# A change to a kernel

A Trainium2 kernel in raw Bass. Each change is traced through the code before it is run; then its result is given, and at the end why.

## The inputs

From the reference program:

~~~python
D_MODEL = 1024
BATCH = 1
SEQ = 256
DEPTH = 2
CONV_WIDTH = D_MODEL // 2
CONV_K = 3
N_HEADS = 8
QK_NOPE_DIM = 64
QK_ROPE_DIM = 32
V_HEAD_DIM = 64
QK_HEAD_DIM = QK_NOPE_DIM + QK_ROPE_DIM
Q_LORA_RANK = 256
KV_LORA_RANK = 128
ROPE_THETA = 10000.0
Q_BLOCK = 128
N_BRANCHES = 2
IN_COLS = 3 * CONV_WIDTH + Q_LORA_RANK + KV_LORA_RANK + QK_ROPE_DIM + N_BRANCHES * D_MODEL
N_EXPERTS = 16
N_GROUPS = 4
EXPERTS_PER_GROUP = N_EXPERTS // N_GROUPS
TOP_K = 2
D_EXPERT = 256
D_SHARED = 256
EPS = 1e-6
kernel_name = "hybrid_conv_mla_grouped_moe_adaln_encoder"
_drawn_inputs = setup_inputs
def setup_inputs(seed: int = 0) -> dict:
    key = jax.random.key(seed)
    ks = jax.random.split(key, 32)
    f32 = jnp.float32
    def nrm(k, shape, fan_in, mult=1.0):
        return jax.random.normal(k, shape, f32) * (mult * fan_in ** -0.5)
    def gain(k, shape):
        return 1.0 + 0.02 * jax.random.normal(k, shape, f32)
    x = jax.random.normal(ks[0], (BATCH, SEQ, D_MODEL), f32)
    c = jax.random.normal(ks[1], (BATCH, D_MODEL), f32)
    offset = jax.random.randint(ks[2], (BATCH, 1), 0, SEQ, dtype=jnp.int32)
    positions = jnp.broadcast_to(jnp.arange(SEQ, dtype=jnp.int32)[None, :], (BATCH, SEQ)) + offset
    L = DEPTH
    return {
        'x': x,
        'c': c,
        'positions': positions,
        'w_ada': nrm(ks[3], (L, D_MODEL, 6 * D_MODEL), D_MODEL, 0.5),
        'b_ada': 0.01 * jax.random.normal(ks[4], (L, 6 * D_MODEL), f32),
        'g_mix': gain(ks[5], (L, D_MODEL)),
        'g_ffn': gain(ks[6], (L, D_MODEL)),
        'w_in': nrm(ks[7], (L, D_MODEL, IN_COLS), D_MODEL),
        'conv_w': nrm(ks[8], (L, CONV_K, CONV_WIDTH), CONV_K),
        'g_q_a': gain(ks[9], (L, Q_LORA_RANK)),
        'w_uq': nrm(ks[10], (L, Q_LORA_RANK, N_HEADS * QK_HEAD_DIM), Q_LORA_RANK),
        'g_kv_a': gain(ks[11], (L, KV_LORA_RANK)),
        'w_ukv': nrm(ks[12], (L, KV_LORA_RANK, N_HEADS * (QK_NOPE_DIM + V_HEAD_DIM)), KV_LORA_RANK),
        'g_qn': gain(ks[13], (L, QK_HEAD_DIM)),
        'g_kn': gain(ks[14], (L, QK_HEAD_DIM)),
        'w_conv_out': nrm(ks[15], (L, CONV_WIDTH, D_MODEL), CONV_WIDTH),
        'w_attn_out': nrm(ks[16], (L, N_HEADS * V_HEAD_DIM, D_MODEL), N_HEADS * V_HEAD_DIM),
        'w_o': nrm(ks[17], (L, D_MODEL, D_MODEL), D_MODEL),
        'w_router': nrm(ks[18], (D_MODEL, N_EXPERTS), D_MODEL),
        'b_router': 0.01 * jax.random.normal(ks[19], (N_EXPERTS,), f32),
        'w_e_gate': nrm(ks[20], (L, N_EXPERTS, D_MODEL, D_EXPERT), D_MODEL),
        'w_e_up': nrm(ks[21], (L, N_EXPERTS, D_MODEL, D_EXPERT), D_MODEL),
        'w_e_down': nrm(ks[22], (L, N_EXPERTS, D_EXPERT, D_MODEL), D_EXPERT),
        'w_s_gate': nrm(ks[23], (L, D_MODEL, D_SHARED), D_MODEL),
        'w_s_up': nrm(ks[24], (L, D_MODEL, D_SHARED), D_MODEL),
        'w_s_down': nrm(ks[25], (L, D_SHARED, D_MODEL), D_SHARED),
    }
def setup_inputs(seed=0):
    import zlib
    import numpy as np
    out = dict(_drawn_inputs(seed))
    spreads = {}
    factors = {'g_q_a': 8.0, 'g_kv_a': 5.121, 'g_qn': 8.0, 'g_kn': 8.0}
    for name, (base, spread) in spreads.items():
        noise = np.random.default_rng([zlib.crc32(name.encode()), seed]).standard_normal(out[name].shape)
        drawn = base * np.exp(spread * noise) if base else spread * noise
        out[name] = __import__('jax').numpy.asarray(drawn.astype(out[name].dtype))
    for name, factor in factors.items():
        out[name] = (out[name] * factor).astype(out[name].dtype)
    return out
~~~

## The kernel

This version passes the check below. Parts that the changes do not touch are left out, as marked.

~~~python
from contextlib import ExitStack
import numpy as np
import concourse.bass as bass
from concourse import mybir
from concourse.alu_op_type import AluOpType as ALU
ACT = mybir.ActivationFunctionType
AX = mybir.AxisListType
F32 = mybir.dt.float32
BF16 = mybir.dt.bfloat16
I32 = mybir.dt.int32
F32R = mybir.dt.float32r
P = 128
EPS = 1e-6
ROPE_THETA = 10000.0
BANK = 512
SLOTS = 64
HIGH_BITS = -4096
CHUNK = 4096
RING = 5
class Signal:
    def __init__(self, sem, per_layer=1):
        self.sem, self.per_layer = sem, per_layer
    def __call__(self, layer, n=1):
        return self.sem, layer * self.per_layer + n
def trunk(nc, x, c, positions, w_ada, b_ada, g_mix, g_ffn, w_in, conv_w, g_q_a, w_uq, g_kv_a, w_ukv,
          g_qn, g_kn, w_conv_out, w_attn_out, w_o, w_router, b_router, w_e_gate, w_e_up, w_e_down,
          w_s_gate, w_s_up, w_s_down, out):
    _, S, D = x.shape
    L = w_in.shape[0]
    CW = w_conv_out.shape[1]
    QR, KR = w_uq.shape[1], w_ukv.shape[1]
    E, F = w_e_gate.shape[1], w_e_gate.shape[3]
    DH = g_qn.shape[1]
    NH = w_uq.shape[2] // DH
    VD = w_attn_out.shape[1] // NH
    ND = w_ukv.shape[2] // NH - VD
    RD = DH - ND
    HALF = RD // 2
    GRP = 4
    EPG = E // GRP
    T = S // P
    C = D // P
    NB = CW // P
    LAT = QR + KR + RD
    QB = QR // P
    PAIRS = E // 2
    GROUPS = S // SLOTS
    EXTRAS = 8
    assert 2 * S // SLOTS <= EXTRAS
    STEPS = PAIRS + 1
    ITERS = EXTRAS // 2 - 1
    SCALE = DH ** -0.5
    FC = F // P
    UNITS = 22
    GATHERED_FIRST = 10
    TURN_BANKS = (5, 6, 7, 6)
    F_LOADED = 6 * 16
    assert (S, D, CW, QR, KR, F, E, NH, DH, VD) == (256, 1024, 512, 256, 128, 256, 16, 8, 96, 64)
    o_cb, o_cc, o_cx = 0, CW, 2 * CW
    o_lat = 3 * CW
    o_ga = o_lat + LAT
    o_gb = o_ga + D
    with ExitStack() as ctx:
        def sb(name, shape, dt=F32):
            return ctx.enter_context(nc.sbuf_tensor(name, shape, dt))
        def signal(name, per_layer=1):
            return Signal(ctx.enter_context(nc.semaphore(name)), per_layer)
        ring = sb("ring", [P, RING, CHUNK])
        w_lat = sb("w_lat", [P, QB * NH * DH + NH * (ND + VD)])
        uq_sb = w_lat[:, 0:QB * NH * DH].rearrange("p (k n) -> p k n", k=QB)
        ukv_sb = w_lat[:, QB * NH * DH:]
        sdown_sb = sb("sdown_sb", [P, FC, D])
        router_sb = sb("router_sb", [P, C, E])
        x_sb = sb("x_sb", [P, T, D])
        gate_rows = sb("gate_rows", [P, 2, D])
        ada_row = sb("ada_row", [P, BANK])
        ada_bias = sb("ada_bias", [P, 2, BANK])
        mod_cols = sb("mod_cols", [P, 2, 3, 2 * C])
        gain = sb("gain", [P, 2, 2, C])
        ident = sb("ident", [P, P])
        tri = sb("tri", [P, P], BF16)
        ones = sb("ones", [P, P], BF16)
        ones_f = sb("ones_f", [P, 32])
        slot_id = sb("slot_id", [P, SLOTS])
        count_up = sb("count_up", [P, E + 1])
        lower = sb("lower", [P, GRP, EPG])
        b_router_sb = sb("b_router_sb", [P, E])
        head_gain = sb("head_gain", [P, L, 2, DH])
        NPRM = 2 * C + QB + 1 + 3 * NB
        cols = sb("cols", [P, L * NPRM])
        c_act = sb("c_act", [P, C, 32])
        c_tmp = sb("c_tmp", [P, 2, C])
        cos_sin = sb("cos_sin", [P, T, 2, HALF])
        freq = sb("freq", [P, HALF])
        pos_i = sb("pos_i", [P, T], I32)
        pos_f = sb("pos_f", [P, T])
        sumsq = sb("sumsq", [P, T, 2])
        mean_sq = sb("mean_sq", [P, 2 * NH])
        rstd = sb("rstd", [P, 2 * NH])
        minus_half = sb("minus_half", [P, 2 * NH])
        top = sb("top", [P, 2, T])
        bias_m = sb("bias_m", [P, 2, T])
        denom = sb("denom", [P, 2, T])
        r_small = sb("r_small", [P, 12, T * E])
# ... lines 105 to 120 left out
        def over(name, start, shape):
            nc.sbuf_base = start
            t = nc.alloc_sbuf_tensor(name, shape, F32R)
            nc.sbuf_base = work_end
            return t
        def work_address(a):
            return work_end - 4 * (17928 - a)
        def part(a, *shape):
            n = int(np.prod(shape))
            names = "abcd"[:len(shape)]
            v = work[:, a:a + n]
            if len(shape) == 1:
                return v
            return v.rearrange(f"p ({' '.join(names)}) -> p {' '.join(names)}",
                               **{k: s for k, s in zip(names, shape)})
# ... lines 136 to 155 left out
        angle = part(11784, 3, T, 2, HALF)
        rows = part(13832, P)
        c_rows = part(14200, P)[0:C, :]
        ids_i = part(14000, SLOTS).bitcast(I32)
        count_i = part(14100, E + 1).bitcast(I32)
        onehot = over("onehot", work_address(2048), [P, T, E, SLOTS])
        weighted = part(4096, T, E, SLOTS)
        combT = over("combT", work_address(6144), [P, PAIRS, S])
        y = w_lat[:, 0:D]
        y_masked = w_lat[:, D:2 * D]
        y_high = over("y_high", work_address(4096), [P, D])
        y_low = over("y_low", work_address(4096 + D), [P, D])
        combT_weighted = w_lat[:, 0:PAIRS * S].rearrange("p (j s) -> p j s", j=PAIRS)
        hE = part(8192, C, E, SLOTS)
        e_tanh = part(16384, 2, F)
        e_act = part(16896, 2, F)
        s_tanh = part(16384, FC, S)
        s_act = w_lat[:, 2 * D:2 * D + FC * S].rearrange("p (c s) -> p c s", c=FC)
        aT = part(17408, FC, P)
        router_out = part(17664, S)
        x_masked = part(8192, T, D)
        x_low = over("x_low", work_address(0), [P, T, D])
        x_high = over("x_high", hT_end - 4 * C * S, [P, T, D])
        listing = part(2048, 2048)
        NF = E * (GROUPS - 1)
        LEAD = 32
        flags = listing[:, 0:NF]
        run_sums = [listing[:, 64 + k * 96:64 + k * 96 + LEAD + NF] for k in range(2)]
        match = listing[:, 256:256 + EXTRAS * NF].rearrange("p (k e g) -> p k e g", k=EXTRAS, e=E)
        is_expert = listing[:, 640:640 + EXTRAS * E].rearrange("p (k e) -> p k e", k=EXTRAS)
        scratch_e = listing[:, 768:768 + EXTRAS * E].rearrange("p (k e) -> p k e", k=EXTRAS)
        is_group = listing[:, 896:896 + EXTRAS * (GROUPS - 1)].rearrange("p (k g) -> p k g", k=EXTRAS)
        group_of = listing[:, 928:928 + EXTRAS]
        expert_f = listing[:, 936:936 + EXTRAS]
        onehot_x = over("onehot_x", work_address(2048 + 1024), [P, T, 2, SLOTS])
        combT_weighted_x = listing[:, 1792:1792 + S]
        weighted_x = listing[:, 1280:1536].rearrange("p (t e s) -> p t e s", t=T, e=2)
        psum = ctx.enter_context(nc.psum_tensor("psum", [P, 8, BANK], F32))
        slot_loaded = [signal(f"slot{i}_loaded") for i in range(RING)]
        x_loaded = signal("x_loaded")
        c_loaded = signal("c_loaded")
        c_psum = signal("c_column_in_psum")
        params_loaded = signal("params_loaded")
        bias_loaded = [signal(f"ada_bias{i}_loaded") for i in range(2)]
        latw_loaded = signal("latw_loaded")
        sdown_loaded = signal("sdown_loaded")
        out_stored = signal("out_stored")
        consts = signal("consts_ready")
        vconsts = signal("vector_consts_ready")
        cols_psum = signal("param_columns_in_psum")
        cols_ready = signal("param_columns_ready")
        c_tanh = signal("c_tanh_ready")
        c_ready = signal("c_act_ready")
        angles_ready = signal("angles_ready")
        rope_ready = signal("cos_sin_ready")
        dve = signal("vector_step_done")
        pool = signal("pool_step_done")
        ada_products_done = signal("ada_products_done", 4)
        ada_scaled = signal("ada_rows_scaled", 8)
        ada_in_psum = signal("ada_in_psum", 2)
        ada_row_ready = signal("ada_row_ready")
        ada_turned = signal("ada_turned")
        mod_ready = signal("mod_columns_ready")
        gate_ready = signal("gate_row_ready", 2)
        gain_ready = signal("gain_ready", 2)
        x_squares = signal("x_squares_ready", 2)
        ms_ready = signal("mean_squares_ready", 5)
        rstd_ready = signal("rstd_ready", 5)
        xn_ready = signal("x_normed", 2 * T)
        xnT_ready = signal("x_turned", 8)
        hT_act = signal("hT_blocks_by_scalar", 4)
        hT_dve = signal("hT_blocks_by_vector", 4)
        lat_psum = signal("latents_in_psum", T)
        lat_squares = signal("latent_squares_ready", T)
        lat_ready = signal("latents_normed", T)
        latT_psum = signal("latents_turned", T)
        latT_ready = signal("latT_ready", T)
        up_psum = signal("up_projections_in_psum", 2 * T)
        qkv_copied = signal("qkv_copied", 2 * T)
        qk_squares = signal("qk_squares_ready", T)
        qk_ready = signal("qk_normed_rotated", T)
        unit_psum = signal("unit_in_psum", UNITS)
        cc_ready = signal("cc_copied", 2)
        u_ready = signal("u_ready", 2)
        conv_ready = signal("conv_gated", 2)
        ya_ready = signal("ya_copied", 4)
        ga_tanh = signal("gate_a_tanh", 4)
        ga_used = signal("gate_a_used", 4)
        gb_tanh = signal("gate_b_tanh", 4)
        qkT_psum = signal("qk_turned", NH)
        qkT_ready = signal("qkT_ready", NH)
        scores_psum = signal("scores_in_psum", NH)
        bias_ready = signal("score_bias_ready", NH)
        exp_done = signal("exp_done", NH)
        probs_ready = signal("probs_ready", NH)
        pT_psum = signal("probs_turned", NH)
        pT_ready = signal("probsT_ready", NH)
        pv_psum = signal("pv_in_psum", NH)
        oT_ready = signal("oT_pair_ready", NH // 2)
        yb_gated = signal("gated_yb_ready", 4)
        merged_ready = signal("merged_ready", 4)
        mix_psum = signal("mixer_out_in_psum", 2 * T)
        mix_added = signal("mixer_added", T)
        router_psum = signal("router_in_psum")
# ... lines 260 to 326 left out
        def chunk(key, pieces, freed_by):
            number[key] = len(chunks)
            chunks.append((pieces, freed_by))
        def ada_chunks(s, parts=range(4)):
            w = w_ada[s // 3, :, (s % 3) * 4 * BANK:(s % 3 + 1) * 4 * BANK].rearrange("(c p) n -> p c n", p=P)
            for i in parts:
                chunk(("ada", s, i), [(2, 0, 0, w[:, 2 * i:2 * i + 2, :])],
                      ada_scaled(s // 3, 4 * (s % 3) - 3 + i) if s % 3 else ada_products_done(s // 3, i + 1))
        def in_chunk(l, key, a, n, freed_by):
            chunk((key, l), [(C, 0, 0, w_in[l, :, a:a + n].rearrange("(c p) n -> p c n", p=P))], freed_by)
        def expert_rows(w, l, i, k, a, n):
            if i < PAIRS:
                return w[l, 2 * i + k, a:a + n].rearrange("(c p) n -> p c n", p=P)
            return lambda experts: w[l, bass.ds(experts[k], 1), a:a + n].rearrange("e (c p) n -> p (e c) n", p=P)
        ada_chunks(0)
        for l in range(L):
# ... lines 343 to 357 left out
            for i in range(2):
                chunk((f"wo{i}", l), [(C, 0, 0, w_o[l, :, i * BANK:(i + 1) * BANK].rearrange("(c p) n -> p c n", p=P))],
                      mix_psum(l, 2 + 2 * i))
            if l + 1 < L:
                ada_chunks(3 * l + 3)
# ... lines 363 to 376 left out
        def slot(key, k):
            return ring[:, number[key] % RING, :].rearrange("p (k n) -> p k n", k=k)
        def loaded(key):
            n = number[key]
            return slot_loaded[n % RING].sem, 16 * len(pieces_before(n))
        def pieces_before(n):
            return [q for i in range(n % RING, n + 1, RING) for q in chunks[i][0]]
        PRM = {}
# ... lines 385 to 389 left out
        NROWS = at
        def col(name, l, i, n=1):
            return cols[:, PRM[name, l] + i:PRM[name, l] + i + n]
# ... lines 393 to 396 left out
        def _(sp):
            sp.wait_ge(c_loaded.sem, 16)
            def listed_expert(k):
                return sp.value_load(extra_expert[0:1, bass.ds(k, 1)], min_val=0, max_val=E - 1)
# ... lines 401 to 422 left out
            experts = None
            for n, (pieces, _) in enumerate(chunks):
                for l in range(L):
                    if n == number["gu", l, PAIRS, 0]:
# ... lines 427 to 461 left out
            def link(ins):
                step[0] += 1
                ins.then_inc(pool.sem, 1)
                gp.wait_ge(pool.sem, step[0])
# ... lines 466 to 477 left out
            def power(l, n, width):
                gp.wait_ge(*ms_ready(l, n))
                gp.tensor_tensor(rstd[:, 0:width], mean_sq[:, 0:width], minus_half[:, 0:width], ALU.pow) \
                    .then_inc(rstd_ready.sem, 1)
                gp.wait_ge(*rstd_ready(l, n))
            def gates(l, which):
                gp.wait_ge(*ada_row_ready(0, 3 * l + 2 + which))
                if l:
                    gp.wait_ge(*(mix_added if which == 0 else moe_added)(l - 1, T))
                first = 0 if which == 0 else 2
                for j in range(2):
                    q = 32 * (first + j)
                    ins = gp.partition_broadcast(gate_rows[:, which, j * BANK:(j + 1) * BANK], ada_row[q:q + 1, :], P)
                    if j == 0:
                        link(ins)
                ins.then_inc(gate_ready.sem, 1)
                gp.wait_ge(*gate_ready(l, which + 1))
# ... lines 495 to 503 left out
        def _(act):
            def load_bias(s):
                if s >= 2:
                    act.wait_ge(*ada_row_ready(0, s - 1))
                for j in range(4):
                    a = ((s % 3) * 4 + j) * BANK
                    act.dma_start(ada_bias[32 * j:32 * j + 32, s % 2, :],
                                  b_ada[s // 3, a:a + BANK].partition_broadcast(32)) \
                        .then_inc(bias_loaded[s % 2].sem, 16)
# ... lines 513 to 532 left out
            def mod_columns(s, bank):
                act.wait_ge(*ada_turned(0, s + 1))
                src = psum[:, bank, :].rearrange("p (b j r) -> p j b r", b=4, r=32)[:, :, :, 0]
                nc.scalar.activation(mod_cols[:, (s // 3) % 2, s % 3, :].rearrange("p (j b) -> p j b", b=4), src,
                                     ACT.Identity).then_inc(mod_ready.sem, 1)
                if s + 2 < 3 * L:
                    load_bias(s + 2)
            def square_x(l, which):
                if not which and not l:
                    act.wait_ge(x_loaded.sem, 16)
                for t in range(T):
                    if which:
                        act.wait_ge(*mix_added(l, t + 1))
                    elif l:
                        act.wait_ge(*moe_added(l - 1, t + 1))
                    ins = nc.scalar.activation(x_squared[:, t, :], x_sb[:, t, :], ACT.Square, accum_out=sumsq[:, t, 0:1])
                ins.then_inc(x_squares.sem, 1)
            def modulate_half(l, which):
                act.wait_ge(*gain_ready(l, which + 1))
                for b in range(2):
                    act.wait_ge(*xnT_ready(l, 4 * which + b + 1))
                    for k in range(2):
                        q = 2 * b + k
                        ins = nc.scalar.activation(hT[:, q, :], psum[:, 3 + b, k * S:(k + 1) * S], ACT.Identity,
                                                   bias=sh_of(l, which)[:, q:q + 1],
                                                   scale=gain[:, l % 2, which, q:q + 1])
                    ins.then_inc(hT_act.sem, 1)
# ... lines 560 to 565 left out
            for l in range(L):
# ... lines 567 to 575 left out
                def copy_cc(j):
                    act.wait_ge(*unit_psum(l, 2 * j + 1))
                    nc.scalar.activation(cc_tmp[:, j, :], psum[:, 0, :], ACT.Identity).then_inc(cc_ready.sem, 1)
# ... lines 579 to 586 left out
                copy_cc(1)
                for n, (t, what, bank) in enumerate(((0, "q", 2), (0, "kv", 4), (1, "q", 6), (1, "kv", 2))):
                    act.wait_ge(*up_psum(l, n + 1))
                    if what == "q":
# ... lines 591 to 599 left out
                def square_qk(t):
                    act.wait_ge(*qkv_copied(l, 2 * t + 2))
                    act.wait_ge(*lat_ready(l, t + 1))
                    if t:
                        act.wait_ge(*ms_ready(l, 3))
                    nc.scalar.activation(sq[:, :, :], qk[:, t].rearrange("p a h d -> p (a h) d"), ACT.Square) \
                        .then_inc(qk_squares.sem, 1)
                def copy_ya(j):
                    act.wait_ge(*unit_psum(l, 7 + j))
                    nc.scalar.activation(merged[:, 2 * j:2 * j + 2, :].rearrange("p c s -> p (c s)"),
                                         psum[:, j % 2, :], ACT.Identity, scale=0.5).then_inc(ya_ready.sem, 1)
                def tanh_unit(n):
                    act.wait_ge(*unit_psum(l, n + 1))
                    if n < 14:
                        j = n - 10
                        if j >= 2:
                            act.wait_ge(*ga_used(l, j - 1))
                        nc.scalar.activation(tanh_a[:, j % 2, :], psum[:, n % 2, :], ACT.Tanh, scale=0.5) \
                            .then_inc(ga_tanh.sem, 1)
                    else:
                        j = n - 14
                        nc.scalar.activation(tanh_b[:, 2 * j:2 * j + 2, :].rearrange("p c s -> p (c s)"),
                                             psum[:, n % 2, :], ACT.Tanh, scale=0.5).then_inc(gb_tanh.sem, 1)
# ... lines 623 to 629 left out
                def copy_qkT(h):
                    act.wait_ge(*qkT_psum(l, h + 1))
                    if h >= 2:
                        act.wait_ge(*scores_psum(l, h - 1))
                    nc.scalar.activation(qkT[0:DH, h % 2].rearrange("p a s -> p (a s)"), psum[0:DH, 2, :],
                                         ACT.Identity).then_inc(qkT_ready.sem, 1)
# ... lines 636 to 674 left out
                def modulate_gathered(n, bank):
                    half, q = divmod(n, C)
                    act.wait_ge(*gather_psum(l, n + 1))
                    nc.scalar.activation(hE[:, q, half * 8:half * 8 + 8, :].rearrange("p e s -> p (e s)"),
                                         psum[:, bank, :], ACT.Identity, bias=sh_of(l, 1)[:, q:q + 1],
                                         scale=gain[:, l % 2, 1, q:q + 1]).then_inc(hE_act.sem, 1)
                for n in range(0, GATHERED_FIRST, 2):
                    modulate_gathered(n, 4 + (n + 2) % 4)
                def read_turned():
                    for b, bank in enumerate(TURN_BANKS):
                        act.wait_ge(*combT_psum(l, b + 1))
                        for k in range(2):
                            ins = nc.scalar.activation(combT_weighted[:, 2 * b + k, :],
                                                       psum[:, bank, k * S:(k + 1) * S], ACT.Identity,
                                                       accum_out=slot_weight[:, 2 * b + k:2 * b + k + 1])
                        ins.then_inc(weights_read.sem, 1)
                    act.wait_ge(*weights_read(l, 4))
                def copy_high(i):
                    for half in range(2):
                        act.wait_ge(*y_masked_ready(l, 2 * i + half + 1))
                        if i:
                            act.wait_ge(*added_psum(l, i))
                        at = slice(half * BANK, (half + 1) * BANK)
                        nc.scalar.activation(y_high[:, at], y_masked[:, at], ACT.Identity).then_inc(y_high_ready.sem, 1)
# ... lines 699 to 751 left out
        def _(ve):
            step = [0]
            def link(ins):
                step[0] += 1
                ins.then_inc(dve.sem, 1)
                ve.wait_ge(dve.sem, step[0])
# ... lines 758 to 794 left out
            def mean_squares(l, n, outs):
                for k, (dst, src, width) in enumerate(outs):
                    ins = nc.vector.tensor_scalar(dst, src, 1.0 / width, EPS, ALU.mult, ALU.add)
                ins.then_inc(ms_ready.sem, 1)
                ve.wait_ge(*rstd_ready(l, n))
            def norm_x(l, which):
                ve.wait_ge(*x_squares(l, which + 1))
                mean_squares(l, 5 if which else 1, [(mean_sq[:, 0:T], sumsq[:, :, 0], D)])
                for t in range(T):
                    nc.vector.tensor_scalar(xn[:, t, :], x_sb[:, t, :], rstd[:, t:t + 1], None, ALU.mult) \
                        .then_inc(xn_ready.sem, 1)
            def add_bias(s, bank):
                ve.wait_ge(*(ada_in_psum(s // 3, s % 3) if s % 3 else ada_products_done(s // 3, 4)))
                ve.wait_ge(bias_loaded[s % 2].sem, 64 * (s // 2 + 1))
                if s:
                    ve.wait_ge(*ada_turned(0, s))
                    if s % 3 == 0:
                        ve.wait_ge(*gate_ready(s // 3 - 1, 2))
                    elif s % 3 == 2:
                        ve.wait_ge(*gate_ready(s // 3, 1))
                nc.vector.tensor_tensor(ada_row[:, :], psum[:, bank, :], ada_bias[:, s % 2, :], ALU.add) \
                    .then_inc(ada_row_ready.sem, 1)
            def gains(s):
                l, k = divmod(s, 3)
                ve.wait_ge(*mod_ready(0, s + 1))
                which = 0 if k == 0 else 1
                nc.vector.scalar_tensor_tensor(out=gain[:, l % 2, which, :], in0=sc_of(l, which), scalar=1.0,
                                               in1=col("g_ffn" if which else "g_mix", l, 0, C),
                                               op0=ALU.add, op1=ALU.mult).then_inc(gain_ready.sem, 1)
                ve.wait_ge(*gain_ready(l, which + 1))
            def modulate_half(l, which):
                for b in range(2, 4):
                    ve.wait_ge(*xnT_ready(l, 4 * which + b + 1))
                    for k in range(2):
                        q = 2 * b + k
                        ins = nc.vector.tensor_scalar(hT[:, q, :], psum[:, 3 + b, k * S:(k + 1) * S],
                                                      gain[:, l % 2, which, q:q + 1], sh_of(l, which)[:, q:q + 1],
                                                      ALU.mult, ALU.add)
                    ins.then_inc(hT_dve.sem, 1)
# ... lines 834 to 839 left out
            for l in range(L):
# ... lines 841 to 875 left out
                for t in range(T):
# ... lines 877 to 886 left out
                    link(ins)
                    if l == 0 and t == 0:
                        ve.wait_ge(*rope_ready(0))
                    x1, x2 = flat[:, :, ND:ND + HALF], flat[:, :, ND + HALF:]
# ... lines 891 to 897 left out
                def gate_a(j):
                    ve.wait_ge(*ga_tanh(l, j + 1))
                    ve.wait_ge(*ya_ready(l, j + 1))
                    m = merged[:, 2 * j:2 * j + 2, :].rearrange("p c s -> p (c s)")
                    nc.vector.scalar_tensor_tensor(out=m, in0=tanh_a[:, j % 2, :], scalar=1.0, in1=m,
                                                   op0=ALU.add, op1=ALU.mult).then_inc(ga_used.sem, 1)
                def copy_oT(j):
                    ve.wait_ge(*pv_psum(l, 2 * j + 2))
                    nc.vector.tensor_copy(oT[:, j, :], psum[:, 7, 0:S]).then_inc(oT_ready.sem, 1)
                def scale_rows(s, i, parts=range(2)):
                    ve.wait_ge(*loaded(("ada", s, i)))
                    w = slot(("ada", s, i), 2)
                    for k in parts:
                        q = 2 * i + k
                        if q == 0:
                            ins = nc.vector.tensor_scalar(ada_acc, w[:, 0, :], c_act[:, 0, 0:1], None, ALU.mult)
                        else:
                            ins = nc.vector.scalar_tensor_tensor(out=ada_acc, in0=w[:, k, :], scalar=c_act[:, q, 0:1],
                                                                 in1=ada_acc, op0=ALU.mult, op1=ALU.add)
                        if k == 0:
                            link(ins)
                        else:
                            ins.then_inc(ada_scaled.sem, 1)
                            ve.wait_ge(*ada_scaled(s // 3, 4 * (s % 3) - 3 + i))
                gate_a(0)
                for h in range(NH):
                    ve.wait_ge(*scores_psum(l, h + 1))
                    link(nc.vector.tensor_reduce(top[:, h % 2, :], psum[:, 4 + h % 2, :].rearrange("p (t s) -> p t s", t=T),
                                                 AX.X, ALU.max))
                    nc.vector.tensor_scalar(bias_m[:, h % 2, :], top[:, h % 2, :], -SCALE, None, ALU.mult) \
                        .then_inc(bias_ready.sem, 1)
                    ve.wait_ge(*exp_done(l, h + 1))
                    link(nc.vector.reciprocal(denom[:, h % 2, :], denom[:, h % 2, :]))
                    for t in range(T):
                        ins = nc.vector.tensor_scalar(probs[:, h % 2, t, :], probs[:, h % 2, t, :],
                                                      denom[:, h % 2, t:t + 1], None, ALU.mult)
                    ins.then_inc(probs_ready.sem, 1)
                    if h < 3:
                        gate_a(1 + h)
                    if h < 4:
                        if h == 0:
                            ve.wait_ge(*unit_psum(l, 10))
                        scale_rows(3 * l + 1, h)
                    elif h < 6:
                        if h == 4:
                            add_bias(3 * l + 1, 3)
                        scale_rows(3 * l + 2, h - 4)
                    if h >= 2 and h % 2 == 0:
                        copy_oT(h // 2 - 1)
                copy_oT(NH // 2 - 1)
                for j in range(4):
                    ve.wait_ge(*unit_psum(l, 19 + j))
                    ve.wait_ge(*gb_tanh(l, j + 1))
                    nc.vector.scalar_tensor_tensor(out=cc_tmp[:, j % 2, :],
                                                   in0=tanh_b[:, 2 * j:2 * j + 2, :].rearrange("p c s -> p (c s)"),
                                                   scalar=1.0, in1=psum[:, j % 2, :], op0=ALU.add, op1=ALU.mult) \
                        .then_inc(yb_gated.sem, 1)
                    ve.wait_ge(*yb_gated(l, j + 1))
                    m = merged[:, 2 * j:2 * j + 2, :].rearrange("p c s -> p (c s)")
                    nc.vector.scalar_tensor_tensor(out=m, in0=cc_tmp[:, j % 2, :], scalar=0.5, in1=m,
                                                   op0=ALU.mult, op1=ALU.add).then_inc(merged_ready.sem, 1)
                    if j < 2:
                        scale_rows(3 * l + 2, 2, [j])
                scale_rows(3 * l + 2, 3)
                def add_gated(half):
                    ve.wait_ge(*gate_ready(l, 1))
                    for t in range(T):
                        ve.wait_ge(*mix_psum(l, half * T + t + 1))
                        tmp = cc_tmp[:, t % 2, :]
                        xs = x_sb[:, t, half * BANK:(half + 1) * BANK]
                        link(nc.vector.tensor_tensor(tmp, psum[:, 2 * t + half, :],
                                                     gate_rows[:, 0, half * BANK:(half + 1) * BANK], ALU.mult))
                        ins = nc.vector.tensor_tensor(xs, xs, tmp, ALU.add)
                        if half:
                            ins.then_inc(mix_added.sem, 1)
                    if not half:
                        link(ins)
                add_gated(0)
                add_bias(3 * l + 2, 4)
                add_gated(1)
                norm_x(l, 1)
                gains(3 * l + 2)
                if l + 1 < L:
                    add_bias(3 * l + 3, 7)
                modulate_half(l, 1)
                if l + 1 < L:
                    gains(3 * l + 3)
                nc.vector.tensor_scalar(x_masked.bitcast(I32), xn.bitcast(I32), HIGH_BITS, None, ALU.bitwise_and) \
                    .then_inc(masked_ready.sem, 1)
                ve.wait_ge(*masked_ready(l))
                nc.vector.tensor_tensor(x_low[:, :, :], xn, x_masked, ALU.subtract).then_inc(low_ready.sem, 1)
                ve.wait_ge(*gate_ready(l, 2))
                ve.wait_ge(sdown_loaded.sem, 16 * (l + 1))
                nc.vector.tensor_tensor(sdown_sb[:, :, :], sdown_sb[:, :, :],
                                        gate_rows[:, 1, :].unsqueeze(1).broadcast_to([P, FC, D]), ALU.mult) \
                    .then_inc(sdown_gated.sem, 1)
                ve.wait_ge(*router_exp(l))
                R = lambda k: r_small[:, k, :]
                link(nc.vector.tensor_scalar(R(1), R(0), 1.0, None, ALU.add))
                link(nc.vector.reciprocal(R(2), R(1)))
                link(nc.vector.tensor_tensor(R(3).rearrange("p (t e) -> p t e", t=T),
                                             R(2).rearrange("p (t e) -> p t e", t=T),
                                             b_router_sb[:, :].unsqueeze(1).broadcast_to([P, T, E]), ALU.add))
                def first_ranks(values, groups, n, rank):
                    full = [P, groups, n, n]
                    v = values.rearrange("p (g i) -> p g i", i=n)
                    vi, vj = v.unsqueeze(3).broadcast_to(full), v.unsqueeze(2).broadcast_to(full)
                    low = lower[:, :, :].unsqueeze(1).broadcast_to(full)
                    a, b, d = (pairwise[:, k, 0:groups] for k in range(3))
                    nc.vector.tensor_tensor(a, vj, vi, ALU.is_gt)
                    link(nc.vector.tensor_tensor(b, vj, vi, ALU.is_equal))
                    link(nc.vector.tensor_tensor(d, b, low, ALU.mult))
                    link(nc.vector.tensor_tensor(b, a, d, ALU.add))
                    link(nc.vector.tensor_reduce(rank.rearrange("p (g i) -> p g i", i=n), b, AX.X, ALU.add))
                first_ranks(R(3), T * GRP, EPG, R(4))
                link(nc.vector.tensor_scalar(R(5), R(4), 2.0, None, ALU.is_lt))
# ... lines 1014 to 1052 left out
                def modulate_gathered(n, bank):
                    half, q = divmod(n, C)
                    ve.wait_ge(*gather_psum(l, n + 1))
                    nc.vector.tensor_scalar(hE[:, q, half * 8:half * 8 + 8, :].rearrange("p e s -> p (e s)"),
                                            psum[:, bank, :], gain[:, l % 2, 1, q:q + 1],
                                            sh_of(l, 1)[:, q:q + 1], ALU.mult, ALU.add).then_inc(hE_dve.sem, 1)
# ... lines 1059 to 1213 left out
        def _(pe):
            def turn(dst, src):
                return nc.tensor.transpose(dst, src, ident[0:src.shape[0], 0:src.shape[0]])
            def ada_products(s, bank):
                for i in range(4):
                    pe.wait_ge(*loaded(("ada", s, i)))
                    w = slot(("ada", s, i), 2)
                    for k in range(2):
                        q = 2 * i + k
                        for j in range(4):
                            ins = nc.tensor.matmul(psum[32 * j:32 * j + 32, bank, :], c_act[:, q, :],
                                                   w[:, k, j * BANK:(j + 1) * BANK], start=q == 0, stop=q == C - 1)
                    ins.then_inc(ada_products_done.sem, 1)
            def ada_reduce(s, bank):
                pe.wait_ge(*ada_scaled(s // 3, 4 * (s % 3)))
                for j in range(4):
                    ins = nc.tensor.matmul(psum[32 * j:32 * j + 32, bank, :], ones_f[:, :],
                                           ada_acc[:, j * BANK:(j + 1) * BANK], start=True, stop=True)
                ins.then_inc(ada_in_psum.sem, 1)
            def ada_turn(s, bank):
                pe.wait_ge(*ada_row_ready(0, s + 1))
                for b in range(4):
                    ins = turn(psum[:, bank, b * P:(b + 1) * P], ada_row[:, b * P:(b + 1) * P])
                ins.then_inc(ada_turned.sem, 1)
            def turn_x(l, which):
                for t in range(T):
                    pe.wait_ge(*xn_ready(l, which * T + t + 1))
                    for b in range(4):
                        for k in range(2):
                            q = 2 * b + k
                            ins = turn(psum[:, 3 + b, k * S + t * P:k * S + (t + 1) * P], xn[:, t, q * P:(q + 1) * P])
                        if t == T - 1:
                            ins.then_inc(xnT_ready.sem, 1)
            HT_ORDER = (0, 1, 4, 5, 2, 3, 6, 7)
            def hT_wait(l, which, n):
                if n % 2 == 0:
                    pe.wait_ge(*(hT_act if n % 4 == 0 else hT_dve)(l, 2 * which + n // 4 + 1))
            def unit(l, n, w, src, k, a, blocks=range(2)):
                b = n % 2
                if n >= 2:
                    pe.wait_ge(*bank_emptied(l, n))
                for m in blocks:
                    for q in range(k):
                        ins = nc.tensor.matmul(psum[:, b, m * S:(m + 1) * S], w[:, q, a + m * P:a + (m + 1) * P],
                                               src[:, q, :], start=q == 0, stop=q == k - 1)
                if m == 1:
                    ins.then_inc(unit_psum.sem, 1)
# ... lines 1261 to 1283 left out
            for l in range(L):
# ... lines 1285 to 1287 left out
                for t in range(T):
                    for n, q in enumerate(HT_ORDER):
                        if t == 0:
                            hT_wait(l, 0, n)
# ... lines 1292 to 1294 left out
                def conv_unit(n, key, a):
                    pe.wait_ge(*loaded((key, l)))
                    unit(l, n, slot((key, l), C), hT, C, a)
# ... lines 1298 to 1306 left out
                def up_q(t, bank):
                    for a, n in ((0, BANK), (BANK, NH * DH - BANK)):
                        for q in range(QB):
                            ins = nc.tensor.matmul(psum[:, bank + a // BANK, 0:n], latT[:, q, t * P:(t + 1) * P],
                                                   uq_sb[:, q, a:a + n], start=q == 0, stop=q == QB - 1)
                    ins.then_inc(up_psum.sem, 1)
                def up_kv(t, bank):
                    for a in range(2):
                        ins = nc.tensor.matmul(psum[:, bank + a, :], latT[:, QB, t * P:(t + 1) * P],
                                               ukv_sb[:, a * BANK:(a + 1) * BANK], start=True, stop=True)
                    ins.then_inc(up_psum.sem, 1)
# ... lines 1318 to 1330 left out
                def gate_unit(n, blocks=range(2)):
                    key = ("ga%d" if n < 14 else "gb%d") % ((n - 10) % 4 // 2)
                    pe.wait_ge(*loaded((key, l)))
                    unit(l, n, slot((key, l), C), hT, C, (n % 2) * S, blocks)
                def turn_qk(h):
                    if h:
                        pe.wait_ge(*qkT_ready(l, h))
                    for a in range(2):
                        for t in range(T):
                            ins = turn(psum[0:DH, 2, a * S + t * P:a * S + (t + 1) * P], qk[:, t, a, h, :])
                    ins.then_inc(qkT_psum.sem, 1)
                def turn_probs(h):
                    pe.wait_ge(*probs_ready(l, h + 1))
                    if h:
                        pe.wait_ge(*pT_ready(l, h))
                    for k in range(T):
                        for t in range(T):
                            ins = turn(psum[:, 6, k * S + t * P:k * S + (t + 1) * P],
                                       probs[:, h % 2, t, k * P:(k + 1) * P])
                    ins.then_inc(pT_psum.sem, 1)
                def apply_probs(h):
                    pe.wait_ge(*pT_ready(l, h + 1))
                    if h >= 2 and h % 2 == 0:
                        pe.wait_ge(*oT_ready(l, h // 2))
                    a = (h % 2) * VD
                    for k in range(T):
                        ins = nc.tensor.matmul(psum[a:a + VD, 7, 0:S], v_sb[:, k, h, :], probsT[:, h % 2, k, :],
                                               start=k == 0, stop=k == T - 1)
                    ins.then_inc(pv_psum.sem, 1)
                gate_unit(10)
                pe.wait_ge(*qk_ready(l, T))
                pe.wait_ge(*qkv_copied(l, 4))
                turn_qk(0)
                for h in range(NH):
                    if h + 1 < NH:
                        turn_qk(h + 1)
                    pe.wait_ge(*qkT_ready(l, h + 1))
                    if h >= 2:
                        pe.wait_ge(*exp_done(l, h - 1))
                    for t in range(T):
                        ins = nc.tensor.matmul(psum[:, 4 + h % 2, t * S:(t + 1) * S],
                                               qkT[0:DH, h % 2, 0, t * P:(t + 1) * P], qkT[0:DH, h % 2, 1, :],
                                               start=True, stop=True)
                    ins.then_inc(scores_psum.sem, 1)
                    if h < 6:
                        gate_unit(11 + h)
                    else:
                        gate_unit(17, [h - 6])
                    if h == 4:
                        ada_reduce(3 * l + 1, 3)
                    elif h == 5:
                        ada_turn(3 * l + 1, 3)
                    turn_probs(h)
                    if h:
                        apply_probs(h - 1)
                apply_probs(NH - 1)
                pe.wait_ge(*oT_ready(l, NH // 2))
                pe.wait_ge(*loaded(("attn", l)))
                for j in range(4):
                    unit(l, 18 + j, slot(("attn", l), NB), oT, NB, j * S)
                pe.wait_ge(*merged_ready(l, 4))
                pe.wait_ge(*mod_ready(0, 3 * l + 2))
                for half in range(2):
                    if half:
                        ada_reduce(3 * l + 2, 4)
                    pe.wait_ge(*loaded((f"wo{half}", l)))
                    w = slot((f"wo{half}", l), C)
                    for t in range(T):
                        for q in range(C):
                            ins = nc.tensor.matmul(psum[:, 2 * t + half, :], merged[:, q, t * P:(t + 1) * P], w[:, q, :],
                                                   start=q == 0, stop=q == C - 1)
                        ins.then_inc(mix_psum.sem, 1)
                        if half and t == 0:
                            ada_turn(3 * l + 2, 4)
                if l + 1 < L:
                    ada_products(3 * l + 3, 7)
                pe.wait_ge(*mod_ready(0, 3 * l + 3))
                turn_x(l, 1)
                if l + 1 < L:
                    ada_turn(3 * l + 3, 7)
                for n, q in enumerate(HT_ORDER):
                    hT_wait(l, 1, n)
                    ins = nc.tensor.matmul(psum[0:E, 0, 0:S], router_sb[:, q, :], hT[:, q, :], start=n == 0,
                                           stop=n == C - 1)
                ins.then_inc(router_psum.sem, 1)
                pe.wait_ge(*loaded(("shared", l)))
                w = slot(("shared", l), C)
                def shared_block(m, bank, sig=None):
                    for q in range(C):
                        ins = nc.tensor.matmul(psum[:, bank, (m % FC) * S:(m % FC + 1) * S], w[:, q, m * P:(m + 1) * P],
                                               hT[:, q, :], start=q == 0, stop=q == C - 1)
                    if sig:
                        ins.then_inc(sig.sem, 1)
                shared_block(0, 4)
                pe.wait_ge(*router_copied(l))
                for t in range(T):
                    ins = turn(psum[:, 6, t * E:(t + 1) * E], router_out[0:E, t * P:(t + 1) * P])
                ins.then_inc(routerT_psum.sem, 1)
                shared_block(1, 4, s_gate_psum)
                shared_block(2, 5)
                pe.wait_ge(*chosen(l))
                if l + 1 < L:
                    pe.wait_ge(*mod_ready(0, 3 * l + 4))
                nc.tensor.matmul(psum[:, 7, 0:E], tri[:, :], sel_b[:, 0, :], start=True, stop=True)
                nc.tensor.matmul(psum[:, 7, E:2 * E], ones[:, :], sel_b[:, 0, :], start=True, stop=False)
                nc.tensor.matmul(psum[:, 7, E:2 * E], tri[:, :], sel_b[:, 1, :], start=False, stop=True)
                nc.tensor.matmul(psum[:, 7, 2 * E:3 * E], ones[:, :], sel_b[:, 0, :], start=True, stop=False)
                nc.tensor.matmul(psum[:, 7, 2 * E:3 * E], ones[:, :], sel_b[:, 1, :], start=False, stop=True) \
                    .then_inc(rank_psum.sem, 1)
                shared_block(3, 5, s_up_psum)
                pe.wait_ge(*onehot_ready(l))
                pe.wait_ge(*ranks_read(l))
                pe.wait_ge(*high_ready(l))
                pe.wait_ge(*low_ready(l))
                def gather(n, bank):
                    half, q = divmod(n, C)
                    for t in range(T):
                        for part_x in (x_high, x_low):
                            ins = nc.tensor.matmul(psum[:, bank, :], part_x[:, t, q * P:(q + 1) * P],
                                                   onehot[:, t, half * 8:half * 8 + 8, :]
                                                   .rearrange("p e s -> p (e s)"),
                                                   start=t == 0 and part_x is x_high,
                                                   stop=t == T - 1 and part_x is x_low)
                    ins.then_inc(gather_psum.sem, 1)
                for n in range(GATHERED_FIRST):
# ... lines 1456 to 1462 left out
                def shared_down():
                    pe.wait_ge(*s_act_ready(l))
                    pe.wait_ge(*sdown_gated(l))
                    for t in range(T):
                        for half in range(2):
                            for q in range(FC):
                                ins = nc.tensor.matmul(psum[:, 2 * t + half, :], s_act[:, q, t * P:(t + 1) * P],
                                                       sdown_sb[:, q, half * BANK:(half + 1) * BANK],
                                                       start=q == 0, stop=False)
                    ins.then_inc(s_down_psum.sem, 1)
                def turn_weighted():
                    pe.wait_ge(*weighted_ready(l))
                    for b, bank in enumerate(TURN_BANKS):
                        if b == 3:
                            pe.wait_ge(*weights_read(l, 2))
                        for k in range(2):
                            for t in range(T):
                                j = 2 * b + k
                                ins = turn(psum[:, bank, k * S + t * P:k * S + (t + 1) * P],
                                           weighted[:, t, 2 * j:2 * j + 2, :].rearrange("p e s -> p (e s)"))
                        ins.then_inc(combT_psum.sem, 1)
# ... lines 1484 to 1506 left out
                def turn_act(i):
                    pe.wait_ge(*act_ready(l, i + 1))
                    if i:
                        pe.wait_ge(*y_read(l, 2 * i))
                    if i < 3:
                        pe.wait_ge(*hE_act(l, GATHERED_FIRST // 2 + i + 1))
                    for q in range(FC):
                        ins = turn(psum[:, 6, q * P:(q + 1) * P], e_act[:, i % 2, q * P:(q + 1) * P])
                    ins.then_inc(aT_psum.sem, 1)
# ... lines 1516 to 1535 left out
                def add_tokens(i):
# ... lines 1537 to 1539 left out
                    for half in range(2):
                        pe.wait_ge(*y_high_ready(l, 2 * i + half + 1))
                        pe.wait_ge(*y_low_ready(l, 2 * i + half + 1))
                        for t in range(T):
                            for part_y in (y_high, y_low):
                                ins = nc.tensor.matmul(psum[:, 2 * t + half, :],
                                                       combT[:, i % PAIRS, t * P:(t + 1) * P],
                                                       part_y[:, half * BANK:(half + 1) * BANK], start=False,
                                                       stop=i == STEPS - 1 and part_y is y_low)
                    ins.then_inc(added_psum.sem, 1)
                def first_extras(i):
                    pe.wait_ge(*y_read(l, 2 * i - 2))
                    if i < 7:
                        pe.wait_ge(*first_onehot(l))
                        for m in range(C // 2):
                            q = (i - 5) * C // 2 + m
                            for t in range(T):
                                for part_x in (x_high, x_low):
                                    ins = nc.tensor.matmul(psum[:, 7, m * P:(m + 1) * P],
                                                           part_x[:, t, q * P:(q + 1) * P],
                                                           onehot_x[:, t].rearrange("p e s -> p (e s)"),
                                                           start=t == 0 and part_x is x_high,
                                                           stop=t == T - 1 and part_x is x_low)
                        ins.then_inc(first_gathered.sem, 1)
                    else:
# ... lines 1565 to 1595 left out
                with pe.If(listed > 2):
                    with pe.Fori(0, ITERS) as j:
                        with pe.If(listed > 2 * j + 2):
                            pe.wait_ge(x_onehot.sem, j + before + 1)
                            for q in range(C):
                                for t in range(T):
                                    for part_x in (x_high, x_low):
                                        ins = nc.tensor.matmul(psum[:, 4 + q % 2, (q // 2) * P:(q // 2 + 1) * P],
                                                               part_x[:, t, q * P:(q + 1) * P],
                                                               onehot_x[:, t].rearrange("p e s -> p (e s)"),
                                                               start=t == 0 and part_x is x_high,
                                                               stop=t == T - 1 and part_x is x_low)
                            ins.then_inc(x_gathered.sem, 1)
                            pe.wait_ge(x_weighted.sem, j + before + 1)
# ... lines 1610 to 1646 left out
_INS = ["x", "c", "positions", "w_ada", "b_ada", "g_mix", "g_ffn", "w_in", "conv_w", "g_q_a", "w_uq", "g_kv_a",
        "w_ukv", "g_qn", "g_kn", "w_conv_out", "w_attn_out", "w_o", "w_router", "b_router", "w_e_gate", "w_e_up",
        "w_e_down", "w_s_gate", "w_s_up", "w_s_down"]
def kernel(**inputs):
# ... lines 1651 to 1654 left out
    for name in _INS:
        a = np.ascontiguousarray(inputs[name])
        arrays[f"in_{name}"] = a
        args.append(nc.dram_tensor(f"in_{name}", a.shape, mybir.dt.from_np(a.dtype), kind="ExternalInput").ap())
    shape = arrays["in_x"].shape
    args.append(nc.dram_tensor("out_0", shape, F32, kind="ExternalOutput").ap())
# ... lines 1661 to 1664 left out
~~~

## The check

Each version is built for the chip and then run in the instruction-level simulator with its race detector on. The run must end, and the outputs must be finite and agree with the reference within bounds. A version can fail by a data race, a semaphore race, a deadlock, NaN or inf, wrong values, a read of memory that it has not written, or a refusal by the build. The simulator fills memory that was never written with NaN and refuses most reads of bytes that still belong to an earlier tile.

## Change 1, to the kernel above

~~~diff
--- before.py
+++ after.py
@@ -1388,7 +1388,6 @@
                 pe.wait_ge(*loaded(("attn", l)))
                 for j in range(4):
                     unit(l, 18 + j, slot(("attn", l), NB), oT, NB, j * S)
-                pe.wait_ge(*merged_ready(l, 4))
                 pe.wait_ge(*mod_ready(0, 3 * l + 2))
                 for half in range(2):
                     if half:
@@ -1397,6 +1396,8 @@
                     w = slot((f"wo{half}", l), C)
                     for t in range(T):
                         for q in range(C):
+                            if half == 0 and t == 0 and q % 2 == 0:
+                                pe.wait_ge(*merged_ready(l, q // 2 + 1))
                             ins = nc.tensor.matmul(psum[:, 2 * t + half, :], merged[:, q, t * P:(t + 1) * P], w[:, q, :],
                                                    start=q == 0, stop=q == C - 1)
                         ins.then_inc(mix_psum.sem, 1)
~~~

### Trace

1. Hunk 1 removes `pe.wait_ge(*merged_ready(l, 4))`, which stood after units 18 to 21 and before the mixer matmuls. Hunk 2 adds `pe.wait_ge(*merged_ready(l, q // 2 + 1))` inside the q loop, only for `half == 0 and t == 0` and even q. The buffers touched are `merged` (read) and PSUM bank `2 * t + half` (written). The semaphore is `merged_ready`, with 4 per layer. No operand, shape or tag is new.

2. The removed wait first covered the data in `merged`. Vector writes `merged[:, 2 * j:2 * j + 2, :]` for j = 0..3 and increments `merged_ready` each time. In layer 0, q=0 waits for 1, q=2 for 2, q=4 for 3, q=6 for 4. In layer 1 the values are 5, 6, 7, 8. Matmul q reads `merged[:, q, ...]`: q=0 and 1 belong to j=0, q=2 and 3 to j=1, and q=6 and 7 to j=3. Each read follows its writer. The passes t=1 and half=1 come after the wait for 4 on the same engine. The operand side closes with `q // 2 + 1`.

3. Can the new waits hang? Vector's loop needs `unit_psum(l, 19 + j)` and `gb_tanh(l, j + 1)`. The four units are issued by PE before the mixer block, and nothing in the j loop needs `mix_psum`. No cycle shows there.

4. The removed wait also covered PSUM. Which banks do the yb units occupy? `unit` uses `b = n % 2`, so unit 18 is in bank 0, 19 in bank 1, 20 in bank 0, 21 in bank 1. Vector reads them as `in1=psum[:, j % 2, :]`: j=0 bank 0, j=1 bank 1, j=2 bank 0, j=3 bank 1. `merged_ready(l, 4)` meant that all four reads were finished, since each merge waits for `yb_gated(l, j + 1)` first.

5. Where does the first mixer group write? At half=0, t=0 the output is `psum[:, 0, :]`, all 512 columns of bank 0, with `start=q == 0`. It now starts after `merged_ready(l, 1)`. That value says only that j=0 is done, hence that unit 18 was read. Unit 20 was placed in the same bank and is read by Vector at j=2.

6. Does another wait hold the q=0 matmul until j=2 has read bank 0?
   - `pe.wait_ge(*mod_ready(0, 3 * l + 2))` concerns step s = 3l+1, whose row was added at h=4 of the attention loop, before the yb loop. It does not cover j=2.
   - `bank_emptied` is left out. Unit 20 reuses bank 0 after unit 18, and unit 21 reuses bank 1 after unit 19, so their reuse needs j=0 and j=1 only. Nothing printed shows a wait for the j=2 read before the mixer.
   - `loaded((f"wo{half}", l))` waits for a weight load. The order of the chunks around it is left out, and no printed line ties that load to `yb_gated(l, 3)`.

7. The middle trips by hand, layer 0: PE issues unit 21 after its bank is free, then finds `merged_ready` at 1 or more and writes bank 0 at q=0 and q=1. At q=2 it needs 2, which Vector posts at j=1, still before the j=2 read; q=2 and q=3 write bank 0 too. Only q=4 needs 3, which comes after j=2's gated product. So four matmuls, q=0 to 3, write bank 0 without any printed order against `in1=psum[:, 0, :]` at j=2. Vector is additionally delayed after j=1 by `scale_rows(3 * l + 2, 2, [j])`, which widens the window while PE needs little after unit 21.

8. What follows from the overlap? The q=0 matmul with `start=True` overwrites unit 20's values, so j=2 could gate a partial mixer sum. Even at a different moment, the Trainium skill's PSUM page states that a TensorE write and a VectorE read in one bank and quadrant at once are a collision, which the hardware does not arbitrate. Both accesses cover all 128 partitions.

9. The remaining places: t=1 writes bank 2 after the wait for 4. Half=1 writes banks 1 and 3, and the j=3 read of bank 1 is behind `merged_ready(l, 4)`, taken at q=6. `ada_reduce(3 * l + 2, 4)` is later still. These stay ordered.

10. Weighing: the operand split is sound, but the bank reuse lost its guard. The unordered pair is the PE write at half=0, t=0, q=0..3 and Vector's read of bank 0 at j=2, in layer 0 first. Wrong values could also follow, but the unordered access is met first by the race detector. The forecast is a data race on PSUM bank 0. The remaining doubt is the unseen chunk order behind `wo0`.

Verdict before the run: it fails with a data race (chance of passing: 4 in 100).

### Result

The version failed with a data race.

~~~text
PsumBankConflict: PSUM bank conflict (core 0): DVE READ(psum) and the earlier PE WRITE(psum) both use PSUM bank 0, partitions 0-31, and nothing orders them: the earlier instruction is PE instruction #483 and engine DVE is only synchronized with PE instructions through #472.
Prior Instruction I-3584 :  PE Matmult wait:S[merged_ready]>=2 out=[dt.float32@psum_set:[[4096, 128], [1, 512]]] in=[dt.float32@ring_set+9216:[[20480, 128], [1, 512]], dt.float32@work_set+512:[[17928, 128], [1, 128]]] start_tensor_calc=False stop_tensor_calc=False tile_size=(128, 128) tile_position=(0, 0) 
Current Instruction I-1762 : DVE TensorScalarPtr wait:S[gate_b_tanh]>=3 out=[dt.float32@work_set+2048:[[17928, 128], [1, 512]]] in=[dt.float32@work_set+12808:[[17928, 128], [1, 512]], 1, dt.float32@psum_set:[[4096, 128], [1, 512]]] op0=AluOpType.add reverse0=False op1=AluOpType.mult reverse1=False apply_transpose=False is_tensor_scalar_addr=False is_scalar_tensor_tensor=True is_tensor_tensor_scan=False negate_second_output=False  update:S[gated_yb_ready]++1
~~~

## Trying a fix

Steps 5 to 7 found it. PE's #483, waiting for `merged_ready` >= 2, is layer 0's q=2 matmul into bank 0; DVE's read, waiting for `gate_b_tanh` >= 3, is j=2. PE must wait for the third `yb_gated`, which that read posts.

~~~diff
--- before.py
+++ after.py
@@ -1390,4 +1390,5 @@
                     unit(l, 18 + j, slot(("attn", l), NB), oT, NB, j * S)
                 pe.wait_ge(*mod_ready(0, 3 * l + 2))
+                pe.wait_ge(*yb_gated(l, 3))
                 for half in range(2):
                     if half:
~~~

`yb_gated(l, 3)` puts both bank 0 reads, j=0 and j=2, before the first mixer write. The j=3 read of bank 1 still precedes `merged_ready(l, 4)`, taken before half=1. Units 18 to 21 are issued before the new wait, and Vector needs no `mix_psum` for j=2, so no cycle arises. The fourth increment follows the third on Vector. The early start before the last merges is kept; a second hidden conflict seems unlikely. Chance of passing: 93 in 100.

The patched version passed the check.

The run confirms that the order given by the third `yb_gated` is enough in both layers and that no deadlock or second fault follows in the simulator; the patched version was not run on a chip. The patch cures the fault. It gives up the start of q=0 to 3 before the j=2 read of bank 0, and keeps their overlap with the merge at j=2 and all of j=3. No other printed place needs mending.

## Why change 1 failed

The rule is that of the Trainium skill's PSUM page: accesses by two engines to one bank and quadrant must be ordered. Before the change, `pe.wait_ge(*merged_ready(l, 4))` put all four of Vector's gated reads before the first mixer matmul.

A chip would be harmed too: PE can overwrite unit 20 before it is read, and the skill says that a simultaneous access is not arbitrated and raises an error.

The trace in hindsight. The forecast was right. Steps 5 to 7 decided it, and they hold.

Step 3 lists what the Vector loop needs but omits `scale_rows(3 * l + 2, 2, [j])`, which waits for `loaded(("ada", s, i))`. The chunk order is left out; the patched version ran to its end, so that load causes no deadlock there.

Step 6 rested on left-out lines for `bank_emptied` and for the chunk order behind `wo0`; the failing run settles that neither orders this pair. Step 8's wrong sum was not run to a value.

To carry over. When one wait before a matmul loop is split into per-operand waits, check also what the full count said about the output PSUM bank: list the last reads and writes of that bank by other engines and the count that each first matmul now waits for.
